# A change to a kernel

A Trainium2 kernel in raw Bass. Each change is traced through the code before it is run; then its result is given, and at the end why.

## The inputs

From the reference program:

~~~python
D_MODEL = 1024
BATCH = 1
SEQ = 256
DEPTH = 1
DEC_BATCH = 8
DEC_SEQ = 8
PAST_LEN = 2048
PAGE_SIZE = 128
MIX_WIDTH = D_MODEL
POOL_WIDTH = MIX_WIDTH // 2
POOL_WINDOWS = (2, 4, 8, 16)
POOL_GROUPS = len(POOL_WINDOWS)
POOL_GROUP_DIM = POOL_WIDTH // POOL_GROUPS
POOL_MAX = max(POOL_WINDOWS)
DN_WIDTH = MIX_WIDTH - POOL_WIDTH
DN_HEAD_DIM = 128
DN_HEADS = DN_WIDTH // DN_HEAD_DIM
CONV_W = 4
DN_CHUNK = 64
IN_WIDTH = POOL_WIDTH + 4 * DN_WIDTH + 2 * DN_HEADS
N_EXPERTS = 32
TOP_K = 4
D_FF = D_MODEL
SWIGLU_LIMIT = 7.0
SWIGLU_ALPHA = 1.702
MOE_BLOCK = 128
PLE_DIM = 256
NORM_EPS = 1e-6
kernel_name = "hybrid_pool_gdn_moe_ple_step"
~~~

The reference program's inputs, by name, type and shape:

~~~text
x_prompt: float32 [1, 256, 1024]
x_sample: float32 [8, 8, 1024]
state_pool: float32 [1, 8, 15, 512]
state_conv: float32 [1, 8, 3, 1536]
state_ssm: float32 [1, 8, 4, 128, 128]
p_prompt: float32 [1, 1, 256, 256]
p_sample: float32 [1, 8, 8, 256]
ln_mix: float32 [1, 1024]
w_in: float32 [1, 1024, 2568]
pool_w: float32 [1, 4, 128, 128]
pool_scale: float32 [1, 512]
conv_w: float32 [1, 4, 1536]
a_log: float32 [1, 4]
dt_bias: float32 [1, 4]
dn_norm: float32 [1, 128]
w_out: float32 [1, 1024, 1024]
ln_moe: float32 [1, 1024]
router_w: float32 [1, 1024, 32]
router_b: float32 [1, 32]
w_gate: float32 [1, 32, 1024, 1024]
b_gate: float32 [1, 32, 1024]
w_up: float32 [1, 32, 1024, 1024]
b_up: float32 [1, 32, 1024]
w_down: float32 [1, 32, 1024, 1024]
b_down: float32 [1, 32, 1024]
ln_ple: float32 [1, 1024]
w_ple_gate: float32 [1, 1024, 1024]
w_ple: float32 [1, 256, 1024]
final_norm: float32 [1024]
~~~

## The kernel

This version passes the check below. Parts that the changes do not touch are left out, as marked.

~~~python
from contextlib import ExitStack
import concourse.bass as bass
from concourse import mybir
F32 = mybir.dt.float32
I32 = mybir.dt.int32
BF16 = mybir.dt.bfloat16
ALU = mybir.AluOpType
ACT = mybir.ActivationFunctionType
AX_X = mybir.AxisListType.X
P = 128
D_MODEL = 1024
KT = D_MODEL // P
SEQ = 256
DB, DS = 8, 8
NSAMP = DB * DS
T = SEQ + NSAMP
TILES = [(0, P), (P, P), (SEQ, NSAMP)]
NT = len(TILES)
# ... lines 19 to 21 left out
PH = max(WINDOWS) - 1
HEADS = 4
CONV = 4
CH = CONV - 1
QKV_T = 3 * HEADS
# ... lines 27 to 47 left out
QEW = (CH + SEQ) + DB * (CH + DS)
LEVELS = 7
OV_MAX = (T * TOPK - 1) // CAP
# ... lines 51 to 67 left out
def trunk_kernel(nc, d, o):
    with ExitStack() as ctx:
# ... lines 70 to 75 left out
        H = sb("h_region", [P, QKV_T * T])
        HT = sb("ht_region", [P, KT * T])
        Q = sb("q_region", [P, QKV_T * QEW])
# ... lines 79 to 99 left out
        PS = ctx.enter_context(nc.psum_tensor("ps", [P, 8, 512], F32))
        x3 = X[:, :].rearrange("p (t d) -> p t d", t=NT)
        h3 = H[:, 0:NT * D_MODEL].rearrange("p (t d) -> p t d", t=NT)
        ct = H[:, :].rearrange("p (c t) -> p c t", c=QKV_T)
        hT = HT[:, :].rearrange("p (k t) -> p k t", k=KT)
        qe = Q[:, :].rearrange("p (c t) -> p c t", c=QKV_T)
        ue = U[:, :].rearrange("p (c t) -> p c t", c=PG)
        zT = Z[:, 0:PG * T].rearrange("p (c t) -> p c t", c=PG)
        ptmp2 = Z[:, PG * T:PG * T + UEW]
# ... lines 109 to 134 left out
        oss = sm(150, 4)
        sqb = [X[:, 0:T], X[:, T:2 * T]]
        rnb = [X[:, o_:o_ + T] for o_ in (640, 2304, 2624)]
# ... lines 138 to 151 left out
        kN = Q[:, 0:1536].rearrange("p (t h d) -> p t h d", t=NT, h=HEADS)
        vN = Q[:, 1536:3072].rearrange("p (t h d) -> p t h d", t=NT, h=HEADS)
        S1 = Q[:, 3072:3584].rearrange("p (h d) -> p h d", h=HEADS)
        kqS = Q[:, 3584:4096].rearrange("p (h t) -> p h t", h=HEADS)
# ... lines 156 to 159 left out
        s0 = ring[:, 7, :].rearrange("p (b h e) -> p b h e", b=DB, h=HEADS)
# ... lines 161 to 168 left out
        gbuf, ubuf, sbuf_, hidf = (Q[:, i * 1024:(i + 1) * 1024] for i in range(4))
        hidT = hidf.rearrange("p (k s) -> p k s", k=KT)
        ybuf = U[:, 0:1024]
        Ssel = U[:, 1024:1408].rearrange("p (t s) -> p t s", t=NT)
        Sgat = U[:, 1408:1792].rearrange("p (t s) -> p t s", t=NT)
        SgT = [H[:, 3072 + 384 * b:3456 + 384 * b].rearrange("p (t s) -> p t s", t=NT) for b in range(2)]
        bias3 = Z[0:3 * E, 0:1536].bitcast(BF16)
        biases = [bias3[:, m * FF:(m + 1) * FF] for m in range(3)]
        bias_f = ring[0:3 * E, 4, 0:3072]
        def rt(i):
            return Q[:, 1024 + i * 96:1120 + i * 96].rearrange("p (t e) -> p t e", t=NT)
        logT = Q[0:E, 0:T]
        Lg, gtm, eqm, cum, sel, exq = (rt(i) for i in range(6))
        m8 = Q[:, 1700:1724].rearrange("p (t e) -> p t e", t=NT)
        ngt = Q[:, 1724:1727]
        den = Q[:, 1727:1730]
        cnt = Q[:, 1730:1762]
        flg = Q[:, 1762:1826].rearrange("p (e b) -> p e b", b=2)
        pos = Q[:, 1826:1890]
        evec = Q[:, 1890:1954].rearrange("p (e b) -> p e b", b=2)
        ovec = Q[:, 1954:2018].rearrange("p (e b) -> p e b", b=2)
        ove_f = Q[:, 2018:2018 + OV_SLOTS]
        cmp_ = Q[:, 2048:2048 + OV_SLOTS * 64].rearrange("p (j x) -> p j x", j=OV_SLOTS)
        wple = ring[:, 0, 0:2048].rearrange("p (k f) -> p k f", k=2)
        pin = ring[:, 1, 0:768].rearrange("p (t f) -> p t f", t=NT)
        pT = ring[:, 1, 1024:1024 + 2 * T].rearrange("p (k t) -> p k t", k=2)
        wpg = ring[:, 2:4, :].rearrange("p s (k f) -> p (s k) f", k=4)
        ppb = ring[:, 4, 0:3072].rearrange("p (t f) -> p t f", t=NT)
        sg3 = Q[:, 0:3072].rearrange("p (t f) -> p t f", t=NT)
# ... lines 198 to 228 left out
        d_ready = sem("d_ready")
        v_step = sem("v_step")
        a_step = sem("a_step")
        g_step = sem("g_step")
        v_mark = sem("v_mark")
# ... lines 234 to 240 stand in the diff
            + [f"ss2{t}" for t in ORDER] + ["exq"] + [f"ss3{t}" for t in range(NT)] + [f"ss4{t}" for t in range(NT)])}
        g_ready = sem("g_ready")
        small_zero = sem("small_zero")
        inv_ready = sem("inv_ready")
        root_ready = sem("root_ready")
# ... lines 246 to 252 left out
        s0_stored = sem("s0_stored")
# ... lines 254 to 267 left out
        def use(name, bank):
            uses[name] = (bank, fills[bank])
            fills[bank] += 1
        rr = [0]
        def nxt(name, banks=range(8)):
            banks = list(banks)
            use(name, banks[rr[0] % len(banks)])
            rr[0] += 1
        for n in ["vec", "sc", "sp"] + [f"hT{t}{hf}" for t in range(NT) for hf in range(2)] + ["ba"]:
            nxt(n)
        for b in IN_ORDER[:2]:
            for c in range(4):
                nxt(f"pr{4 * b + c}")
        nxt("gcs")
        nxt("egs")
# ... lines 283 to 289 stand in the diff
        for t in range(NT):
# ... lines 291 to 300 stand in the diff
                nxt(f"P{s}{t}")
            for t in ts:
                if s < LEVELS - 1 and (t < 2 or s < 2):
                    nxt(f"Q{s}{t}")
                nxt(f"QT{s}{t}")
# ... lines 306 to 319 stand in the diff
            for n, b in (("ga", 6), ("gb", 7), ("xta", 6), ("xtb", 7), ("sgt", 6)):
                use(f"{n}{r_}", b)
            bases.append([n - 13 * MID * r_ for n in fills])
            for b in (6, 7):
                fills[b] += 13 * MID
            for t in range(NT):
                for hf in range(2):
                    use(f"sc{r_}{t}{hf}", 6 + hf)
        use("pT0", 0), use("pT1", 1)
        for n in ([f"pp{t}{hf}" for t in range(NT) for hf in range(2)]
                  + [f"tT{t}{hf}" for t in range(NT) for hf in range(2)]
                  + [f"pg{t}{hf}" for t in range(NT) for hf in range(2)]):
            nxt(n)
        def bank(name):
            return PS[:, uses[name][0], :]
# ... lines 335 to 338 left out
        def is_filled(eng, name):
            b, k = uses[name]
            eng.wait_ge(filled[b], k + 1)
# ... lines 342 to 344 left out
        def fsem(name):
            return filled[uses[name][0]]
# ... lines 347 to 364 left out
        def _(sp):
# ... lines 366 to 391 left out
            sp.dma_start(s0, d["state_ssm"][0].rearrange("b h d e -> d b h e")).then_inc(s0_in, 16)
# ... lines 393 to 400 left out
            is_drained(sp, "oT0")
# ... lines 402 to 405 left out
            is_drained(sp, "oT2"), is_drained(sp, "oT1")
# ... lines 407 to 409 left out
            sp.wait_ge(v_mark, VM["split"])
            load_chunk(sp, 4, 0, chunk_in[4])
            for c in range(5, 8):
                if c < 7:
                    is_filled(sp, "op11")
                else:
                    sp.wait_ge(s0_stored, 16)
# ... lines 417 to 430 left out
            sp.wait_ge(v_mark, VM["table"])
# ... lines 432 to 457 left out
            for t, (t0, n) in enumerate(TILES):
                sp.wait_ge(v_mark, VM[f"yout{t}"])
# ... lines 460 to 465 left out
        def _(pool):
# ... lines 467 to 484 left out
            step(g.affine_select(out=sv, in_=sv, compare_op=ALU.is_ge, fill=0.0, base=0,
                                 pattern=[[-DS, DB], [0, DS]], channel_multiplier=1))
            step(g.affine_select(out=sv, in_=sv, compare_op=ALU.is_ge, fill=0.0, base=DS - 1,
# ... lines 488 to 490 left out
            v0 = lmask[:, 0, :].rearrange("p (b h s) -> p b h s", h=2, s=1)[:, :, 1, :]
            step(g.affine_select(out=v0, in_=v0, compare_op=ALU.not_equal, fill=1.0, base=0,
                                 pattern=[[-2, P // 2], [0, 1]], channel_multiplier=1))
            for s in range(1, LEVELS):
# ... lines 495 to 498 left out
                step(g.affine_select(out=vs, in_=vs, compare_op=ALU.is_ge, fill=0.0, base=-z,
                                     pattern=[[-2 * z, nb], [0, z]], channel_multiplier=1))
                step(g.affine_select(out=vs, in_=vs, compare_op=ALU.is_ge, fill=0.0, base=2 * z - 1,
# ... lines 502 to 531 left out
            is_filled(pool, "kqs")
            for h in range(HEADS):
                step(g.tensor_tensor(s0[:, :, h, :], s0[:, :, h, :],
                                     egs[:, h, :].unsqueeze(2).broadcast_to([P, DB, P]), ALU.mult), g_ready)
            is_drained(pool, "v2")
            is_drained(pool, f"QT20")
            is_filled(pool, "o2")
            for h in range(HEADS):
                if h:
                    is_filled(pool, f"ns{h - 1}b")
                step(g.tensor_tensor(vmask, vN[0:NSAMP, 2, h, :].unsqueeze(1).broadcast_to([NSAMP, DB, P]),
                                     seg[:, 0:NSAMP:DS].unsqueeze(2).broadcast_to([NSAMP, DB, P]), ALU.mult), vmasked)
        @block.scalar
        def _(act):
# ... lines 546 to 561 left out
            copy(vecs[:, :], bank("vec")[:, 0:77], "vec")
            act.wait_ge(ext_zero, PG + QKV_T)
            is_filled(act, "sc")
            scv = bank("sc")[:, 0:QKV_T * DB * CH].rearrange("p (c b r) -> p c b r", c=QKV_T, b=DB)
# ... lines 566 to 569 left out
            spv = bank("sp")[:, 0:PG * DB * PH].rearrange("p (c b r) -> p c b r", c=PG, b=DB)
# ... lines 571 to 573 left out
            def silu_conv(c):
                act.wait_ge(acc_ready, convord[c] + 1)
                step(a.activation(ct[:, c, :], ct[:, c, :], ACT.Silu), ct_ready)
            def square(i):
                if i >= 2:
                    is_filled(act, f"ss{i - 2}")
                step(a.activation(sqb[i % 2], ct[:, NORMED[i], :], ACT.Square), sq_ready)
            def evacuate(c):
                name = f"pr{c}"
                is_filled(act, name)
                src = bank(name)
                if c >= 16:
                    step(a.activation(zT[:, c - 16, :], src[:, 0:T], ACT.Silu), dsem(name), uses[name][1] + 1)
                    return
                v, cc, hist = (ue, c, PH) if c < 4 else (qe, c - 4, CH)
                step(a.activation(prompt_cols(v, cc, hist), src[:, 0:SEQ], ACT.Copy))
                step(a.activation(sample_cols(v, cc, hist), src[:, SEQ:T].rearrange("p (b s) -> p b s", b=DB),
                                  ACT.Copy), dsem(name), uses[name][1] + 1)
            act.wait_ge(v_mark, VM["ba"])
# ... lines 593 to 595 left out
            act.wait_ge(v_mark, VM["sp_in"])
            step(a.activation(tmp12[:, :, :], tmp12[:, :, :], ACT.Exp, scale=-1.0))
            step(a.activation(tmp12[:, :, :], tmp12[:, :, :], ACT.Ln, bias=1.0), a_mark, AM["lg"])
            prev = []
            for b in IN_ORDER[:2]:
                for c in range(4 * b, 4 * b + 4):
                    evacuate(c)
# ... lines 603 to 608 left out
            act.wait_ge(v_mark, VM["gcs"])
# ... lines 610 to 613 left out
            step(a.activation(egs[:, :, :], bank("egs")[:, 0:HEADS * DB].rearrange("p (h b) -> p h b", h=HEADS),
                              ACT.Exp), dsem("egs"), uses["egs"][1] + 1)
            for i in range(8):
                evacuate(VU[i])
                if 1 <= i <= 4:
                    silu_conv(7 + i)
                if i:
                    root(rnb[(i - 1) % 3])
                if i + 2 < 8:
# ... lines 623 to 631 stand in the diff
                copy(outrow[0:CH, i * 512:(i + 1) * 512], bank(f"cnp{i}")[0:CH, :], f"cnp{i}")
            for i in range(3):
                copy(outrow[0:DB * CH, 1536 + i * 512:2048 + i * 512], bank(f"cns{i}")[0:DB * CH, :], f"cns{i}")
            act.dma_start(o[3][0, 0], outrow[0:CH, 0:1536]).then_inc(hist_stored, 16)
            act.dma_start(o[6][0].rearrange("b r c -> (b r) c"), outrow[0:DB * CH, 1536:3072]).then_inc(hist_stored, 16)
# ... lines 637 to 639 left out
            for t, (t0, n) in enumerate(TILES):
                act.wait_ge(v_mark, VM[f"diff{t}"])
                step(a.activation(scratch[t][0], scratch[t][0], ACT.Exp), a_mark, AM[f"E{t}"])
            for t, (t0, n) in enumerate(TILES):
                copy(kN[0:n, t], bank(f"kN{t}")[0:n, :].rearrange("p (h d) -> p h d", h=HEADS), f"kN{t}")
            for t, (t0, n) in enumerate(TILES):
                copy(vN[0:n, t], bank(f"vN{t}")[0:n, :].rearrange("p (h d) -> p h d", h=HEADS), f"vN{t}")
            for t in ORDER:
                root(tmp12[0:TILES[t][1], t, :])
            act.wait_ge(v_mark, VM["S2"])
            act.dma_start(o[4][0, 0].rearrange("h d e -> d h e"), S1).then_inc(ssm_stored, 16)
            for t in ORDER:
                t0, n = TILES[t]
                act.wait_ge(v_mark, VM[f"x2{t}"])
# ... lines 654 to 666 stand in the diff
            NSTEP = 8
            def turns(lo, hi, base):
                with act.Fori(lo, hi) as i:
                    for half in range(2):
                        n0 = [0]
# ... lines 672 to 692 left out
            act.wait_ge(v_mark, VM["table"])
# ... lines 694 to 717 left out
            copy(pT[:, 0, :], bank("pT0")[:, 0:T], "pT0")
            copy(pT[:, 1, :], bank("pT1")[:, 0:T], "pT1")
            for t, (t0, n) in enumerate(TILES):
                act.wait_ge(v_mark, VM[f"moe{t}"])
# ... lines 722 to 724 left out
            for t, (t0, n) in enumerate(TILES):
                for hf in range(2):
                    copy(ppb[0:n, t, hf * 512:(hf + 1) * 512], bank(f"pp{t}{hf}")[0:n, :], f"pp{t}{hf}")
            def final_square(t):
                t0, n = TILES[t]
                act.wait_ge(v_mark, VM[f"y{t}"])
                step(a.activation(h3[0:n, t, :], x3[0:n, t, :], ACT.Square, accum_out=ss[0:n, t:t + 1]),
                     a_mark, AM[f"ss4{t}"])
            for t, (t0, n) in enumerate(TILES):
                for hf in range(2):
                    nm = f"pg{t}{hf}"
                    is_filled(act, nm)
                    step(a.activation(sg3[0:n, t, hf * 512:(hf + 1) * 512], bank(nm)[0:n, :], ACT.Sigmoid),
# ... lines 738 to 743 left out
        def _(pe):
            mm = nc.tensor.matmul
            seen = [0] * 8
            def fill(name):
                b, k = uses[name]
                assert k == seen[b], (name, k, seen[b])
                seen[b] += 1
                can_fill(pe, name)
                return PS[:, b, :]
            def tr(out, in_):
                n = in_.shape[0]
                return nc.tensor.transpose(out, in_, ident[0:n, 0:n])
            pe.wait_ge(consts, 1)
            pe.wait_ge(vecs_in, 16 * 6)
            tr(fill("vec")[:, 0:77], vrows).then_inc(fsem("vec"), 1)
            pe.wait_ge(hist_in, 32)
            ps = fill("sc")
            for c in range(QKV_T):
                last = tr(ps[:, c * 24:(c + 1) * 24], st_conv[:, c * P:(c + 1) * P])
            last.then_inc(fsem("sc"), 1)
            ps = fill("sp")
            for c in range(PG):
                last = tr(ps[:, c * 120:(c + 1) * 120], st_pool[:, c * P:(c + 1) * P])
            last.then_inc(fsem("sp"), 1)
            def transposes(prefix, ready=None, order=range(NT)):
                for t in order:
                    t0, n = TILES[t]
                    if ready:
                        pe.wait_ge(v_mark, VM[f"{ready}{t}"])
                    for hf in range(2):
                        ps = fill(f"{prefix}{t}{hf}")
                        for k in range(4):
                            c0 = (hf * 4 + k) * P
                            last = tr(ps[:, k * n:(k + 1) * n], h3[0:n, t, c0:c0 + P])
                        last.then_inc(fsem(f"{prefix}{t}{hf}"), 1)
# ... lines 779 to 784 left out
            ps = fill("ba")
# ... lines 786 to 789 left out
            last.then_inc(fsem("ba"), 1)
            def project(c):
                i = IN_ORDER.index(c // 4)
                if c % 4 == 0:
                    pe.wait_ge(win_in[i], 16)
                w = ring[:, i, :].rearrange("p (k c) -> p k c", k=KT)
                name = f"pr{c}"
                ps = fill(name)
                for k in range(KT):
                    last = mm(ps[:, 0:T], w[:, k, (c % 4) * P:(c % 4 + 1) * P], hT[:, k, :],
                              start=(k == 0), stop=(k == KT - 1))
                last.then_inc(fsem(name), 1)
                if c % 4 == 3:
                    is_filled(pe, name)
                    pe.nop().then_inc(win_used, 1)
            for b in IN_ORDER[:2]:
                for c in range(4):
                    project(4 * b + c)
            pe.wait_ge(consts, 3)
            pe.wait_ge(v_mark, VM["g"])
            ps = fill("gcs")
# ... lines 811 to 813 left out
            last.then_inc(fsem("gcs"), 1)
            ps = fill("egs")
            for h in range(HEADS):
                last = mm(ps[:, h * DB:(h + 1) * DB], gl[0:NSAMP, 2, h:h + 1].broadcast_to([NSAMP, P]),
                          seg[:, 0:NSAMP:DS], start=True, stop=True)
            last.then_inc(fsem("egs"), 1)
            for i in range(8):
                project(VU[i])
                ps = fill(f"ss{i}")
# ... lines 823 to 829 stand in the diff
                last = tr(ps[0:PH, c * P:(c + 1) * P], ue[:, c, SEQ:SEQ + PH])
            last.then_inc(fsem("npp"), 1)
            ps = fill("nps")
# ... lines 833 to 838 stand in the diff
                ps = fill(f"cnp{i}")
                for c in range(4):
                    last = tr(ps[0:CH, c * P:(c + 1) * P], qe[:, 4 * i + c, SEQ:SEQ + CH])
                last.then_inc(fsem(f"cnp{i}"), 1)
            for i in range(3):
                ps = fill(f"cns{i}")
                for c in range(4):
                    last = tr(ps[0:DB * CH, c * P:(c + 1) * P], clast[:, 4 * i + c, :])
                last.then_inc(fsem(f"cns{i}"), 1)
            pe.wait_ge(poolw_in, 16)
            for g in range(PG):
                pe.wait_ge(d_ready, g + 1)
                ps = fill(f"pm{g}")
                mm(ps[:, 0:SEQ], poolw[:, g, :], prompt_cols(ue, g, PH), start=True, stop=True)
                mm(ps[:, SEQ:T], poolw[:, g, :], sample_cols(ue, g, PH), start=True, stop=True
                   ).then_inc(fsem(f"pm{g}"), 1)
            def per_head(name, n, m, lhs, rhs, rows=None):
                ps = fill(name)
                for h in range(HEADS):
                    last = mm(ps[0:n, h * m:(h + 1) * m], lhs(h), rhs(h), start=True, stop=True)
                last.then_inc(fsem(name), 1)
            pe.wait_ge(norm_ready, 8)
            pe.wait_ge(ct_ready, QKV_T)
            for t, (L, one, t0, n) in enumerate(tilepart):
# ... lines 863 to 874 stand in the diff
                for b in range(DB):
                    c = SEQ + b * DS
                    last = mm(ps[:, h, :, b * DS:(b + 1) * DS], s0[:, b, h, :], ct[:, h:h + 5:4, c:c + DS],
                              start=True, stop=True)
            last.then_inc(fsem("kqs"), 1)
            for t, (t0, n) in enumerate(TILES):
                pe.wait_ge(v_mark, VM[f"U{t}"])
                ps = fill(f"T{t}")
# ... lines 883 to 888 stand in the diff
                    n = TILES[t][1]
                    sc = scratch[t]
                    if s == 1:
                        is_drained(pe, f"T{t}")
                    else:
                        is_drained(pe, f"QT{s - 1}{t}")
                    per_head(f"P{s}{t}", n, n, lambda h: sc[2][:, h, :], lambda h: sc[4][:, h, :])
                for t in ts:
# ... lines 897 to 899 left out
                    if f"Q{s}{t}" in uses:
                        per_head(f"Q{s}{t}", n, n, lambda h: sc[3][:, h, :], lambda h: sc[5][:, h, :])
                    per_head(f"QT{s}{t}", n, n, lambda h: sc[5][:, h, :], lambda h: sc[3][:, h, :])
                if s == 2:
                    is_drained(pe, "kqs")
                    for nm, q in (("R2k", 1), ("R2q", 0)):
                        ps = fill(nm)
                        for h in range(HEADS):
                            last = tr(ps[0:NSAMP, h * P:(h + 1) * P], kqS[:, h, q * NSAMP:(q + 1) * NSAMP])
                        last.then_inc(fsem(nm), 1)
            pe.wait_ge(v_mark, VM["kd"])
            is_drained(pe, f"QT{LEVELS - 1}0")
            per_head("v0", P, P, lambda h: scratch[0][3][:, h, :], lambda h: vN[:, 0, h, :])
            is_drained(pe, "R2k"), is_drained(pe, "QT22")
            per_head("v2", NSAMP, P, lambda h: scratch[2][3][:, h, :], lambda h: vN[0:NSAMP, 2, h, :])
            is_drained(pe, "v0")
            per_head("S1", P, P, lambda h: kN[:, 0, h, :], lambda h: vN[:, 0, h, :])
            per_head("o0", P, P, lambda h: scratch[0][1][:, h, :], lambda h: vN[:, 0, h, :])
            is_drained(pe, "S1")
            per_head("kS1", P, P, lambda h: ct[:, 4 + h, P:SEQ], lambda h: S1[:, h, :])
            is_drained(pe, "v2")
            per_head("o2", NSAMP, P, lambda h: scratch[2][1][:, h, :], lambda h: vN[0:NSAMP, 2, h, :])
            per_head("qS1", P, P, lambda h: ct[:, h, P:SEQ], lambda h: S1[:, h, :])
            is_drained(pe, "kS1"), is_drained(pe, f"QT{LEVELS - 1}1")
            per_head("v1", P, P, lambda h: scratch[1][3][:, h, :], lambda h: vN[:, 1, h, :])
            def turn_outputs(t):
                t0, n = TILES[t]
                pe.wait_ge(v_mark, VM[f"rs{t}"])
                ps = fill(f"oT{t}")
                for h in range(HEADS):
                    last = tr(ps[:, h * n:(h + 1) * n], oN[t][0:n, h, :])
                last.then_inc(fsem(f"oT{t}"), 1)
            def state_update(h):
                pe.wait_ge(vmasked, h + 1)
                for q in range(2):
                    nm = f"ns{h}{'ab'[q]}"
                    mm(fill(nm), kN[0:NSAMP, 2, h, :],
                       vmask[:, 4 * q:4 * q + 4, :].rearrange("p b d -> p (b d)"), start=True, stop=True
                       ).then_inc(fsem(nm), 1)
            wo = ring[:, 5:7, :].rearrange("p s (k f) -> p (s k) f", k=4)
            def output_projection(t):
                t0, n = TILES[t]
                is_drained(pe, f"oT{t}")
                for hf in range(2):
                    ps = fill(f"op{t}{hf}")
                    for k in range(KT):
                        last = mm(ps[0:n, :], hT[:, k, t0:t0 + n], wo[:, k, hf * 512:(hf + 1) * 512],
                                  start=(k == 0), stop=(k == KT - 1))
                    last.then_inc(fsem(f"op{t}{hf}"), 1)
            turn_outputs(0)
            is_drained(pe, "v1")
# ... lines 951 to 958 stand in the diff
            output_projection(0)
# ... lines 960 to 968 stand in the diff
                    is_drained(pe, f"rT{t}{hf}")
            ps = fill("lg")
            for k in range(KT):
                last = mm(ps[0:E, 0:T], wrout[:, k, :], hT[:, k, :], start=(k == 0), stop=(k == KT - 1))
            last.then_inc(fsem("lg"), 1)
            is_drained(pe, "lg")
            ps = fill("lgT")
# ... lines 976 to 981 stand in the diff
                for u in range(t):
                    mm(ps[:, t * E:(t + 1) * E], ones[:, :], sel[:, u, :], start=(u == 0), stop=False)
                mm(ps[:, t * E:(t + 1) * E], strict[:, :], sel[:, t, :], start=(t == 0), stop=True)
            for u in range(NT):
                last = mm(ps[:, NT * E:(NT + 1) * E], ones[:, :], sel[:, u, :], start=(u == 0), stop=(u == NT - 1))
            last.then_inc(fsem("rk"), 1)
# ... lines 988 to 992 left out
                    last.then_inc(sm_, 1)
            def turn(k0, fills, src):
                for hf in range(2):
                    ps, sm_ = fills(k0 + hf)
                    for k in range(4):
# ... lines 998 to 1003 stand in the diff
                gather(0, lambda k: (fill(names[k]), fsem(names[k])), None)
                is_drained(pe, names[0]), is_drained(pe, names[1])
                turn(2, lambda k: (fill(names[k]), fsem(names[k])), xg)
                ps = fill(names[4])
                for t in range(NT):
                    last = tr(ps[:, t * P:(t + 1) * P], Sgat[:, t, :])
                last.then_inc(fsem(names[4]), 1)
# ... lines 1011 to 1014 left out
            def turns(lo, hi, base):
                with pe.Fori(lo, hi) as i:
                    for half in range(2):
# ... lines 1018 to 1023 left out
                        def product(c0, b0, lhs, bias):
# ... lines 1025 to 1027 left out
                            for c in range(c0, c0 + CPM):
                                pe.wait_ge(chunk_in[half * CPP + c], i * 32 + 32)
                                w = slot(half * CPP + c)
                                for kk in range(2):
                                    k = (c - c0) * 2 + kk
# ... lines 1033 to 1049 left out
                        pe.wait_ge(v_mark, VM["ybuf_zero" if lo == 0 else "ybuf_zero_mid"])
# ... lines 1051 to 1058 left out
                        for t in range(NT):
                            last = tr(ps[:, t * P:(t + 1) * P], Sgat[:, t, :])
# ... lines 1061 to 1069 left out
            def run_of_pairs(r_):
                lo, hi = r_ * MID, r_ * (TURNS - MID) + MID
                first_pair(r_)
                turns(lo, hi, bases[r_])
                for b in (6, 7):
                    seen[b] += 13 * (hi - lo)
            def last_scatter(r_):
                pe.wait_ge(y_act, 2 * MID * (r_ + 1) + 1)
                scatter(lambda t, hf: (fill(f"sc{r_}{t}{hf}"), fsem(f"sc{r_}{t}{hf}")), SgT[1])
# ... lines 1079 to 1085 left out
            pe.wait_ge(v_mark, VM["table"])
            n_ov = pe.value_load(ov_n[0:1, 0:1], min_val=0, max_val=OV_MAX)
            with pe.Fori(0, OV_GROUPS) as grp:
                with pe.If(grp * OV_PER < n_ov):
                    with pe.Fori(0, OV_PER) as jj:
                        j = grp * OV_PER + jj
                        with pe.If(j < n_ov):
# ... lines 1093 to 1096 left out
                            def ovproduct(c0, b0, lhs, bias):
# ... lines 1098 to 1100 left out
                                for c in range(c0, c0 + 2):
                                    pe.wait_ge(ovch_in[c], j * 16 + 16)
                                    w = ring[:, c, :].rearrange("p (k f) -> p k f", k=4)
                                    for kk in range(4):
                                        k = (c - c0) * 4 + kk
# ... lines 1106 to 1120 left out
                            for k, ts in ((6, (0, 1)), (7, (2,))):
                                ps, sm_ = ovaux(k)
                                for q, t in enumerate(ts):
                                    last = tr(ps[:, q * P:(q + 1) * P], Sgat[:, t, :])
# ... lines 1125 to 1130 left out
            pe.wait_ge(v_mark, VM["sel_mid"])
# ... lines 1132 to 1135 left out
            for k in range(2):
                ps = fill(f"pT{k}")
                for t, (t0, n) in enumerate(TILES):
                    last = tr(ps[:, t0:t0 + n], pin[0:n, t, k * P:(k + 1) * P])
                last.then_inc(fsem(f"pT{k}"), 1)
            last_scatter(1)
            is_drained(pe, "pT0"), is_drained(pe, "pT1")
            for t, (t0, n) in enumerate(TILES):
                for hf in range(2):
# ... lines 1145 to 1148 left out
                    last.then_inc(fsem(f"pp{t}{hf}"), 1)
            transposes("tT", "h3")
            pe.wait_ge(wpg_in, 16)
            for t, (t0, n) in enumerate(TILES):
                is_drained(pe, f"tT{t}0"), is_drained(pe, f"tT{t}1")
                for hf in range(2):
                    cs = slice(hf * 512, (hf + 1) * 512)
                    ps = fill(f"pg{t}{hf}")
                    for k in range(KT):
                        last = mm(ps[0:n, :], hT[:, k, t0:t0 + n], wpg[:, k, cs], start=(k == 0), stop=(k == KT - 1))
                    last.then_inc(fsem(f"pg{t}{hf}"), 1)
        @block.vector
        def _(dve):
# ... lines 1162 to 1165 left out
            def mark(ins, name):
                marked[0] += 1
                assert VM[name] == marked[0], (name, VM[name], marked[0])
                ins.then_inc(v_mark, 1)
                dve.wait_ge(v_mark, marked[0])
            def drain(ins, name):
                step(ins, dsem(name), uses[name][1] + 1)
# ... lines 1173 to 1188 left out
            def evac_hT(prefix, ln, order=range(NT)):
                for t in order:
                    t0, n = TILES[t]
                    for hf in range(2):
# ... lines 1193 to 1195 left out
                        drain(v.tensor_tensor(hT[:, hf * 4:hf * 4 + 4, t0:t0 + n],
                                              bank(name)[:, 0:4 * n].rearrange("p (k t) -> p k t", k=4), w,
# ... lines 1198 to 1201 left out
            bav = bank("ba")[:, 0:24].rearrange("p (t c) -> p t c", t=NT)
            dve.wait_ge(smalls_in, 64)
            for t, (t0, n) in enumerate(TILES):
                step(v.tensor_tensor(tmp12[0:n, t, :], bav[0:n, t, HEADS:2 * HEADS], dtb[0:n, :], ALU.add))
                ins = v.tensor_copy(beta[0:n, t, :], bav[0:n, t, 0:HEADS])
                drain(ins, "ba") if t == NT - 1 else step(ins)
            mark(v.tensor_scalar(gl[:, :, :], tmp12[:, :, :], 0.0, None, ALU.max), "ba")
            mark(v.scalar_tensor_tensor(out=tmp12[:, :, :], in0=tmp12[:, :, :], scalar=-1.0, in1=tmp12[:, :, :],
                                        op0=ALU.mult, op1=ALU.max), "sp_in")
            def conv(c):
# ... lines 1212 to 1214 left out
                for out, col in ((ct[:, c, 0:SEQ], lambda j: qe[:, c, j:j + SEQ]),
                                 (ct[:, c, SEQ:T].rearrange("p (b s) -> p b s", b=DB),
                                  lambda j: sample_cols(qe, c, CH, j))):
                    step(v.tensor_scalar(out, col(0), vec("conv_w", c), None, ALU.mult))
                    for j in range(1, CONV):
                        ins = v.scalar_tensor_tensor(out=out, in0=col(j), scalar=vec("conv_w", j * QKV_T + c),
                                                     in1=out, op0=ALU.mult, op1=ALU.add)
                        step(ins, acc_ready if j == CONV - 1 and len(out.shape) == 3 else None)
            dve.wait_ge(a_mark, AM["lg"])
# ... lines 1224 to 1227 left out
            mark(v.tensor_scalar(gl[:, :, :], gl[:, :, :], -1.0, None, ALU.mult), "g")
# ... lines 1229 to 1231 left out
            for t, (t0, n) in enumerate(TILES):
                step(v.tensor_copy(gc[0:n, t, :], bank("gcs")[0:n, t * 4:t * 4 + 4]))
                ins = v.tensor_copy(egl[0:n, t, :], bank("gcs")[0:n, 12 + t * 4:16 + t * 4])
                drain(ins, "gcs") if t == NT - 1 else step(ins)
            mark(v.tensor_tensor(kdec[:, :, :], egl[:, :, :], gc[:, :, :], ALU.subtract), "gcs")
            for i in range(8 + 1):
                if i < 8:
                    f = float(P) if NORMED[i] < 4 else 1.0
                    is_filled(dve, f"ss{i}")
                    drain(v.tensor_scalar(rnb[i % 3], bank(f"ss{i}")[:, 0:T], f, f * EPS, ALU.mult, ALU.add), f"ss{i}")
# ... lines 1242 to 1244 left out
                if i:
# ... lines 1246 to 1248 left out
                    step(v.tensor_tensor(ct[:, c, :], ct[:, c, :], rnb[(i - 1) % 3], ALU.mult), norm_ready)
# ... lines 1250 to 1252 left out
            is_filled(dve, "npp"), is_filled(dve, "nps")
            for c, w in enumerate(WINDOWS):
# ... lines 1255 to 1258 left out
                u0 = ue[:, c, PH:PH + w]
                step(v.tensor_tensor(u0, ptmp[:, PH:PH + w], u0, ALU.subtract))
# ... lines 1261 to 1267 left out
            for g in range(PG):
                is_filled(dve, f"pm{g}")
                drain(v.tensor_scalar(hT[:, g, :], bank(f"pm{g}")[:, 0:T], vec("pool_scale", g), None, ALU.mult), f"pm{g}")
            def ps4(name, n, m):
                return bank(name)[0:n, 0:HEADS * m].rearrange("p (h t) -> p h t", h=HEADS)
            for t, (t0, n) in enumerate(TILES):
                D = scratch[t][0]
                is_filled(dve, f"G{t}")
                drain(v.tensor_tensor(D, ps4(f"G{t}", n, n), over(gc[0:n, t, :], HEADS, n), ALU.subtract), f"G{t}")
                mark(v.tensor_scalar(D, D, 0.0, None, ALU.min), f"diff{t}")
            for t, (L, one, t0, n) in enumerate(tilepart):
                D, At, N, Um, Tm, Pm = scratch[t]
                dve.wait_ge(a_mark, AM[f"E{t}"])
                step(v.tensor_tensor(D, D, heads(L[0:n, 0:n], n), ALU.mult))
                is_filled(dve, f"kk{t}")
                drain(v.tensor_tensor(N, ps4(f"kk{t}", n, n), D, ALU.mult), f"kk{t}")
                is_filled(dve, f"qk{t}")
                drain(v.tensor_tensor(At, ps4(f"qk{t}", n, n), D, ALU.mult), f"qk{t}")
# ... lines 1286 to 1296 stand in the diff
                    n = TILES[t][1]
                    is_filled(dve, f"P{s}{t}")
                    drain(v.tensor_tensor(scratch[t][5], ps4(f"P{s}{t}", n, n), heads(lmask[0:n, s, 0:n], n), ALU.mult),
                          f"P{s}{t}")
                for t in ts:
                    n = TILES[t][1]
                    for nm, m in ((f"Q{s}{t}", 4), (f"QT{s}{t}", 3)):
                        if nm in uses:
                            is_filled(dve, nm)
                            drain(v.tensor_tensor(scratch[t][m], scratch[t][m], ps4(nm, n, n), ALU.subtract), nm)
                if s == 3:
                    is_drained(dve, "vN2")
# ... lines 1309 to 1311 left out
                    drain(v.tensor_tensor(vN[0:NSAMP, 2], vN[0:NSAMP, 2], oN[2], ALU.subtract), "R2k")
                    is_filled(dve, "R2q")
                    drain(v.tensor_tensor(qS2, ps4("R2q", NSAMP, P), over(egc[0:NSAMP, 2, :], HEADS, P), ALU.mult),
                          "R2q")
                if s == 4:
                    for t, (t0, n) in enumerate(TILES):
                        is_drained(dve, f"kN{t}")
                        ins = v.tensor_tensor(kN[0:n, t], kN[0:n, t], over(kdec[0:n, t, :], HEADS, P), ALU.mult)
                        mark(ins, "kd") if t == NT - 1 else step(ins)
            def new_value(t, name):
                n = TILES[t][1]
                is_filled(dve, name)
                drain(v.tensor_tensor(vN[0:n, t], ps4(name, n, P), over(beta[0:n, t, :], HEADS, P), ALU.mult), name)
# ... lines 1325 to 1332 left out
            def output_scale(t):
# ... lines 1334 to 1336 left out
                mark(v.tensor_tensor(oN[t][0:n], oN[t][0:n], over(tmp12[0:n, t, :], HEADS, P), ALU.mult), f"rs{t}")
            def output_turned(t):
                t0, n = TILES[t]
                is_filled(dve, f"oT{t}")
                is_drained(dve, "pr19")
                drain(v.scalar_tensor_tensor(out=hT[:, 4:8, t0:t0 + n], in0=ps4(f"oT{t}", P, n),
                                             scalar=vec("dn_norm"), in1=zT[:, :, t0:t0 + n],
                                             op0=ALU.mult, op1=ALU.mult), f"oT{t}")
            new_value(0, "v0")
            is_filled(dve, "S1")
            drain(v.tensor_copy(S1, ps4("S1", P, P)), "S1")
            new_value(2, "v2")
            E1, T1 = scratch[1][0], scratch[1][4]
            is_filled(dve, "kS1")
            is_drained(dve, "vN1")
            step(v.tensor_tensor(E1, ps4("kS1", P, P), over(egc[:, 1, :], HEADS, P), ALU.mult))
            drain(v.tensor_tensor(vN[:, 1], vN[:, 1], E1, ALU.subtract), "kS1")
            is_filled(dve, "o0")
            drain(v.tensor_copy(oN[0], ps4("o0", P, P)), "o0")
            output_norm(0)
            is_filled(dve, "qS1")
            drain(v.tensor_tensor(T1, ps4("qS1", P, P), over(egc[:, 1, :], HEADS, P), ALU.mult), "qS1")
            new_value(1, "v1")
            output_scale(0)
            is_filled(dve, "o2")
            drain(v.tensor_tensor(oN[2], ps4("o2", NSAMP, P), qS2, ALU.add), "o2")
            output_norm(2)
            is_filled(dve, "o1")
            drain(v.tensor_tensor(oN[1], ps4("o1", P, P), T1, ALU.add), "o1")
# ... lines 1366 to 1370 left out
            step(v.tensor_tensor(S1, S1, over(egl[:, 1, :], HEADS, P), ALU.mult))
            is_filled(dve, "S2")
            mark(v.tensor_tensor(S1, S1, ps4("S2", P, P), ALU.add), "S2")
            drain(v.tensor_copy(oss[:, 0:1], bank("S2")[:, 0:1]), "S2")
            def state_add(h):
                dve.wait_ge(g_ready, PG + h + 1)
                for q in range(2):
                    nm = f"ns{h}{'ab'[q]}"
# ... lines 1379 to 1387 stand in the diff
                for hf in range(2):
                    nm = f"op{t}{hf}"
                    is_filled(dve, nm)
                    xs = x3[0:n, t, hf * 512:(hf + 1) * 512]
                    drain(v.tensor_tensor(xs, bank(nm)[0:n, :], xs, ALU.add), nm)
                mark(v.memset(H[64:P, 2048:3072], 0.0) if t == 2 else v.memset(small[:, 159:160], 0.0), f"x2{t}")
            def second_norm(t):
# ... lines 1395 to 1397 left out
                mark(v.tensor_scalar(h3[0:n, t, :], x3[0:n, t, :], rstd[0:n, t:t + 1], None, ALU.mult), f"h2{t}")
# ... lines 1399 to 1402 left out
            for lo, hi in ((E, 3 * E), (2 * E, 3 * E)):
                for p0 in range(lo, hi, E):
                    rows = slice(p0, p0 + E)
                    step(v.tensor_tensor(bias_f[rows], bias_f[rows], bias3[rows], ALU.subtract))
                    ins = v.tensor_copy(bias3[rows], bias_f[rows])
                    mark(ins, "split") if lo == 2 * E else step(ins)
            add_projection(2)
# ... lines 1410 to 1419 stand in the diff
                ins = v.tensor_copy(Lg[0:n, t, :], bank("lgT")[0:n, t * E:(t + 1) * E])
                drain(ins, "lgT") if t == NT - 1 else step(ins)
            for t in range(NT):
                step(v.max(m8[:, t, :], Lg[:, t, :]))
            mark(v.tensor_tensor(exq[:, :, :], Lg[:, :, :], m8[:, :, 0:1].broadcast_to([P, NT, E]), ALU.subtract), "m8")
            kth = m8[:, :, TOPK - 1:TOPK].broadcast_to([P, NT, E])
# ... lines 1426 to 1433 left out
            step(v.tensor_tensor(sel[:, :, :], gtm[:, :, :], eqm[:, :, :], ALU.add))
            mark(v.memset(sel[NSAMP:P, NT - 1, :], 0.0), "sel")
            dve.wait_ge(a_mark, AM["exq"])
            step(v.tensor_tensor(exq[:, :, :], exq[:, :, :], sel[:, :, :], ALU.mult))
# ... lines 1438 to 1440 left out
            mark(v.tensor_tensor(gate[:, 0:E, :].rearrange("p e t -> p t e"), exq[:, :, :],
                                 den.unsqueeze(2).broadcast_to([P, NT, E]), ALU.mult), "gates")
            is_filled(dve, "rk")
            rkv = bank("rk")[:, 0:NT * E].rearrange("p (t e) -> p t e", t=NT)
            rankv = rank[:, 0:E, :].rearrange("p e t -> p t e")
            step(v.scalar_tensor_tensor(out=exq[:, :, :], in0=rkv, scalar=1.0, in1=sel[:, :, :],
                                        op0=ALU.add, op1=ALU.mult))
            step(v.tensor_scalar(rankv, exq[:, :, :], -1.0, None, ALU.add))
            drain(v.tensor_copy(cnt, bank("rk")[:, NT * E:(NT + 1) * E]), "rk")
# ... lines 1450 to 1460 left out
            def scaled_turn(name, k0):
                w = vec("ln_moe", k0, 4).unsqueeze(2).broadcast_to([P, 4, P])
                return (xgT[:, k0:k0 + 4, :], name.rearrange("p (k s) -> p k s", k=4), w, ALU.mult)
            def first_pair(r_):
                e = 4 * MID * r_
# ... lines 1466 to 1471 stand in the diff
                mark(v.memset(ybuf, 0.0), "ybuf_zero_mid" if r_ else "ybuf_zero")
                is_filled(dve, f"sgt{r_}")
            first_pair(0)
            for bi, off in enumerate(OV_OFF):
                step(v.tensor_scalar(flg[:, :, bi], cnt, float(off), None, ALU.is_gt))
# ... lines 1477 to 1490 left out
            mark(v.tensor_copy(ov_n[:, :], pos[:, 63:64]), "table")
# ... lines 1492 to 1535 left out
            def add_y(r_):
                for t, (t0, n) in enumerate(TILES):
                    for hf in range(2):
                        nm = f"sc{r_}{t}{hf}"
                        is_filled(dve, nm)
                        xs = x3[0:n, t, hf * 512:(hf + 1) * 512]
                        drain(v.tensor_tensor(xs, bank(nm)[0:n, :], xs, ALU.add), nm)
                    if r_:
                        mark(v.memset(small[:, 159:160], 0.0), f"moe{t}")
# ... lines 1545 to 1594 left out
            for t, (t0, n) in enumerate(TILES):
                dve.wait_ge(a_mark, AM[f"ss3{t}"])
                rsqrt_of(rstd[0:n, t:t + 1], ss[0:n, t:t + 1], 1.0 / D_MODEL)
                mark(v.tensor_scalar(h3[0:n, t, :], x3[0:n, t, :], rstd[0:n, t:t + 1], None, ALU.mult), f"h3{t}")
            evac_hT("tT", "ln_ple")
            for t, (t0, n) in enumerate(TILES):
                for hf in range(2):
# ... lines 1602 to 1605 left out
                    ins = v.tensor_tensor(x3[0:n, t, cs], x3[0:n, t, cs], sg3[0:n, t, cs], ALU.add)
                    mark(ins, f"y{t}") if hf else step(ins)
# ... lines 1608 to 1634 left out
~~~

## The check

Each version is built for the chip and then run in the instruction-level simulator with its race detector on. The run must end, and the outputs must be finite and agree with the reference within bounds. A version can fail by a data race, a semaphore race, a deadlock, NaN or inf, wrong values, a read of memory that it has not written, or a refusal by the build. The simulator fills memory that was never written with NaN and refuses most reads of bytes that still belong to an earlier tile.

## Change 1, to the kernel above

~~~diff
--- before.py
+++ after.py
@@ -234,7 +234,7 @@
         a_mark = sem("a_mark")
         VM = {n: i + 1 for i, n in enumerate(
             ["ba", "sp_in", "g", "gcs"] + [f"diff{t}" for t in range(NT)] + [f"U{t}" for t in range(NT)]
-            + ["kd", "rs0", "rs2", "rs1", "S2", "x20", "h20", "split", "x22", "h22", "x21", "h21", "S0", "m8", "sel", "gates", "ybuf_zero", "table",
+            + ["kd", "rs0", "rs2", "rs1", "S2", "x20", "h20", "split", "x22", "h22", "x21", "h21", "m8", "sel", "gates", "S0", "ybuf_zero", "table",
                "sel_mid", "ybuf_zero_mid"] + [f"moe{t}" for t in range(NT)] + [f"h3{t}" for t in range(NT)] + [f"y{t}" for t in range(NT)] + [f"yout{t}" for t in range(NT)])}
         AM = {n: i + 1 for i, n in enumerate(
             ["ss", "exps", "ea", "lg", "gexp"] + [f"E{t}" for t in range(NT)]
@@ -283,7 +283,7 @@
         for i in range(8):
             nxt(f"pr{VU[i]}")
             nxt(f"ss{i}")
-        for n in ["pr16", "pr17", "npp", "nps", "pr18", "pr19", "cnp0", "cnp1", "cnp2", "cns0", "cns1", "cns2"]:
+        for n in ["pr16", "npp", "nps", "pr17", "pr18", "pr19", "cnp0", "cnp1", "cnp2", "cns0", "cns1", "cns2"]:
             nxt(n)
         for g in range(PG):
             nxt(f"pm{g}")
@@ -291,10 +291,8 @@
             nxt(f"G{t}")
             nxt(f"kk{t}")
             nxt(f"qk{t}")
-        for n in [f"kN{t}" for t in range(NT)] + [f"vN{t}" for t in range(NT)] + ["kqs"]:
+        for n in ["kqs", "T0", "kN0", "kN1", "kN2", "T1", "vN0", "vN1", "vN2", "T2"]:
             nxt(n)
-        for t in range(NT):
-            nxt(f"T{t}")
         for s in range(1, LEVELS):
             ts = [t for t in range(NT) if t < 2 or s < 3]
             for t in ts:
@@ -306,14 +304,13 @@
             if s == 2:
                 nxt("R2k")
                 nxt("R2q")
-        for n in ["v0", "v2", "S1", "o0", "kS1", "o2", "qS1", "v1", "oT0", "o1", "oT2", "S2", "ns0a", "ns0b",
-                  "ns1a", "ns1b", "op00", "op01", "oT1", "op20", "op21", "op10", "op11",
-                  "ns2a", "ns2b", "ns3a", "ns3b"]:
+        for n in ["v0", "v2", "S1", "o0", "kS1", "o2", "qS1", "v1", "oT0", "o1", "oT2", "S2",
+                  "op00", "op01", "oT1", "op20", "op21", "op10", "op11"]:
             nxt(n)
         for t in ORDER:
             for hf in range(2):
                 nxt(f"rT{t}{hf}")
-        for n in ["lg", "lgT", "rk"]:
+        for n in ["ns0a", "ns0b", "ns1a", "ns1b", "lg", "lgT", "ns2a", "ns2b", "rk", "ns3a", "ns3b"]:
             nxt(n)
         bases = []
         for r_ in range(2):
@@ -623,9 +620,9 @@
                     square(i + 2)
             root(rnb[7 % 3])
             evacuate(16)
-            evacuate(17)
             copy(outrow[0:PH, 3072:3584], bank("npp")[0:PH, :], "npp")
             copy(outrow[0:NSAMP, 3584:4096], bank("nps")[0:NSAMP, :], "nps")
+            evacuate(17)
             evacuate(18)
             evacuate(19)
             for i in range(3):
@@ -654,13 +651,14 @@
                 step(a.activation(h3[0:n, t, :], x3[0:n, t, :], ACT.Square, accum_out=ss[0:n, t:t + 1]),
                      a_mark, AM[f"ss2{t}"])
                 root(rstd[0:n, t:t + 1])
-            act.wait_ge(v_mark, VM["S0"])
-            act.dma_start(o[7][0].rearrange("b h d e -> d b h e"), s0).then_inc(s0_stored, 16)
             is_filled(act, "lg")
             step(a.activation(logT, bank("lg")[0:E, 0:T], ACT.Identity, bias=rb), dsem("lg"), uses["lg"][1] + 1)
             act.wait_ge(v_mark, VM["m8"])
             step(a.activation(exq[:, :, :], exq[:, :, :], ACT.Exp), a_mark, AM["exq"])
             def first_pair(r_):
+                if r_ == 0:
+                    act.wait_ge(v_mark, VM["S0"])
+                    act.dma_start(o[7][0].rearrange("b h d e -> d b h e"), s0).then_inc(s0_stored, 16)
                 copy(xg[:, 0:512], bank(f"ga{r_}"), f"ga{r_}")
                 copy(xg[:, 512:1024], bank(f"gb{r_}"), f"gb{r_}")
                 copy(SgT[0][:, :, :], bank(f"sgt{r_}")[:, 0:384].rearrange("p (t s) -> p t s", t=NT), f"sgt{r_}")
@@ -823,7 +821,6 @@
                 pe.wait_ge(sq_ready, i + 1)
                 mm(ps[:, 0:T], ones[:, :], sqb[i % 2], start=True, stop=True).then_inc(fsem(f"ss{i}"), 1)
             project(16)
-            project(17)
             pe.wait_ge(packed, QKV_T + PG)
             ps = fill("npp")
             for c in range(PG):
@@ -833,6 +830,7 @@
             for c in range(PG):
                 last = tr(ps[0:NSAMP, c * P:(c + 1) * P], ulast[:, c, :])
             last.then_inc(fsem("nps"), 1)
+            project(17)
             project(18)
             project(19)
             for i in range(3):
@@ -863,12 +861,6 @@
                 per_head(f"G{t}", n, n, lambda h: gl[0:n, t, h:h + 1].broadcast_to([n, n]), lambda h: L[0:n, 0:n])
                 per_head(f"kk{t}", n, n, lambda h: ct[:, 4 + h, t0:t0 + n], lambda h: ct[:, 4 + h, t0:t0 + n])
                 per_head(f"qk{t}", n, n, lambda h: ct[:, 4 + h, t0:t0 + n], lambda h: ct[:, h, t0:t0 + n])
-            for pre, c0 in (("kN", 4), ("vN", 8)):
-                for t, (t0, n) in enumerate(TILES):
-                    ps = fill(f"{pre}{t}")
-                    for h in range(HEADS):
-                        last = tr(ps[0:n, h * P:(h + 1) * P], ct[:, c0 + h, t0:t0 + n])
-                    last.then_inc(fsem(f"{pre}{t}"), 1)
             ps = fill("kqs").rearrange("p (h q t) -> p h q t", h=HEADS, q=2)
             pe.wait_ge(s0_in, 16)
             for h in range(HEADS):
@@ -883,6 +875,13 @@
                 for h in range(HEADS):
                     last = tr(ps[0:n, h * n:(h + 1) * n], scratch[t][3][:, h, :])
                 last.then_inc(fsem(f"T{t}"), 1)
+                if t < 2:
+                    pre, c0 = (("kN", 4), ("vN", 8))[t]
+                    for u, (u0, m) in enumerate(TILES):
+                        ps = fill(f"{pre}{u}")
+                        for h in range(HEADS):
+                            last = tr(ps[0:m, h * P:(h + 1) * P], ct[:, c0 + h, u0:u0 + m])
+                        last.then_inc(fsem(f"{pre}{u}"), 1)
             for s in range(1, LEVELS):
                 ts = [t for t in range(NT) if t < 2 or s < 3]
                 for t in ts:
@@ -951,8 +950,6 @@
             per_head("o1", P, P, lambda h: scratch[1][1][:, h, :], lambda h: vN[:, 1, h, :])
             turn_outputs(2)
             per_head("S2", P, P, lambda h: kN[:, 1, h, :], lambda h: vN[:, 1, h, :])
-            state_update(0)
-            state_update(1)
             pe.wait_ge(wout_in, 32)
             for g in range(PG):
                 is_drained(pe, f"pm{g}")
@@ -960,9 +957,9 @@
             turn_outputs(1)
             output_projection(2)
             output_projection(1)
-            state_update(2)
-            state_update(3)
             transposes("rT", "h2", ORDER)
+            state_update(0)
+            state_update(1)
             pe.wait_ge(smalls_in, 64)
             for t in range(NT):
                 for hf in range(2):
@@ -976,6 +973,7 @@
             for t, (t0, n) in enumerate(TILES):
                 last = tr(ps[0:n, t * E:(t + 1) * E], logT[:, t0:t0 + n])
             last.then_inc(fsem("lgT"), 1)
+            state_update(2)
             pe.wait_ge(v_mark, VM["sel"])
             ps = fill("rk")
             for t in range(NT):
@@ -998,6 +996,7 @@
                         c0 = (hf * 4 + k) * P
                         last = tr(ps[:, k * P:(k + 1) * P], src[:, c0:c0 + P])
                     last.then_inc(sm_, 1)
+            state_update(3)
             pe.wait_ge(v_mark, VM["split"])
             def first_pair(r_):
                 names = [f"{n}{r_}" for n in ("ga", "gb", "xta", "xtb", "sgt")]
@@ -1286,11 +1285,11 @@
                 step(v.tensor_tensor(N, N, over(beta[0:n, t, :], HEADS, n), ALU.mult))
                 step(v.tensor_tensor(Pm, N, heads(lmask[0:n, 0, 0:n], n), ALU.mult))
                 mark(v.tensor_tensor(Um, heads(ident[0:n, 0:n], n), Pm, ALU.subtract), f"U{t}")
+            is_filled(dve, "kqs")
+            drain(v.tensor_copy(kqS, bank("kqs").rearrange("p (h t) -> p h t", h=HEADS)), "kqs")
             for t, (t0, n) in enumerate(TILES):
                 is_filled(dve, f"T{t}")
                 drain(v.tensor_copy(scratch[t][4], ps4(f"T{t}", n, n)), f"T{t}")
-            is_filled(dve, "kqs")
-            drain(v.tensor_copy(kqS, bank("kqs").rearrange("p (h t) -> p h t", h=HEADS)), "kqs")
             for s in range(1, LEVELS):
                 ts = [t for t in range(NT) if t < 2 or s < 3]
                 for t in ts:
@@ -1379,9 +1378,7 @@
                     is_filled(dve, nm)
                     sv = s0[:, 4 * q:4 * q + 4, h, :]
                     drain(v.tensor_tensor(sv, sv, ps4(nm, P, P), ALU.add), nm)
-            state_add(0)
             output_turned(1)
-            state_add(1)
             def add_projection(t):
                 t0, n = TILES[t]
                 dve.wait_ge(xagain_in[t], 16)
@@ -1410,10 +1407,9 @@
             second_norm(2)
             add_projection(1)
             second_norm(1)
-            state_add(2)
-            state_add(3)
-            mark(v.memset(oss[:, 0:1], 0.0), "S0")
             evac_hT("rT", "ln_moe", ORDER)
+            state_add(0)
+            state_add(1)
             step(v.memset(Lg[:, :, :], 0.0))
             is_filled(dve, "lgT")
             for t, (t0, n) in enumerate(TILES):
@@ -1466,6 +1462,10 @@
                 a1, a2, a3 = select(None, None, 0, rank[:, e:e + 2, :], gate[:, e:e + 2, :], ident3[:, e:e + 2])
                 step(run(a1)), step(run(a2))
                 mark(run(a3), "sel_mid") if r_ else step(run(a3), pair_sel)
+                if r_ == 0:
+                    state_add(2)
+                    state_add(3)
+                    mark(v.memset(oss[:, 0:1], 0.0), "S0")
                 for nm, k0 in ((f"xta{r_}", 0), (f"xtb{r_}", 4)):
                     is_filled(dve, nm)
                     drain(v.tensor_tensor(*scaled_turn(bank(nm), k0)), nm)
~~~

### Trace

1. The hunks in order.
- VM: "S0" moves from before "m8" to after "gates".
- Bank names: npp and nps go before pr17. kqs goes first, with T0, T1, T2 interleaved among kN and vN. The eight ns fills move behind rT and interleave with lg, lgT, rk.
- ScalarE: evacuate(17) goes after the npp/nps copies. The s0 store and its S0 wait move into first_pair(0).
- PE: project(17) after nps. kN/vN transposes go inside the T loop. state_update(0), (1) go after rT, (2) after lgT, (3) after rk.
- DVE: the kqs drain goes before T. state_add(0), (1) go after evac rT. state_add(2), (3) and the S0 mark go inside first_pair(0).

2. VM numbering. DVE marks in program order are "m8", "sel", "gates", then first_pair(0) with `mark(v.memset(oss[:, 0:1], 0.0), "S0")`, then "ybuf_zero", then "table". The list reads `"m8", "sel", "gates", "S0", "ybuf_zero", "table"`. For r_=1 the S0 branch is skipped and "sel_mid", "ybuf_zero_mid" follow. `assert VM[name] == marked[0]` holds.

3. PE fill order against `uses`. PE emits pr16, npp, nps, pr17, pr18, pr19, and the list agrees. Next it emits kqs, T0, kN0..2, T1, vN0..2, T2, and the list agrees. After rT it emits ns0a, ns0b, ns1a, ns1b, lg, lgT, ns2a, ns2b, rk, ns3a, ns3b, which also agrees. The assert in `fill` holds.

4. Does pr17 behind npp hang? PE waits `packed` before npp. The packing lines are left out, but pr17 feeds only zT and not ue or qe. ScalarE does evacuate(16), copies npp and nps, then evacuates 17, the same sequence as PE. No cycle shows in the printed lines.

5. Do the interleaved T fills hang? Number kqs=0, T0=1, kN0..2=2..4, T1=5, vN0..2=6..8, T2=9. vN2 reuses the kqs bank, which DVE drains right after the U marks. T2 reuses T0's bank, drained by `drain(v.tensor_copy(scratch[t][4], ...` for t=0. DVE reaches T1 after T0, and kN0..2 use banks last held by G/kk/qk fills, drained before the U1 mark. This closes without a cycle.

6. Is kqS written too early over qe? kqS is Q[:, 3584:4096], inside the qe area of chunks 10 and 11. DVE writes it after `is_filled(dve, "kqs")`. The kqs fill follows cnp2 and cns2 in PE order, and the Trainium skill's TensorE page has matmuls completing in program order. The qe readers on PE are therefore done.

7. Deadlock around S0. ScalarE first_pair(0) waits S0. DVE needs ns2a..ns3b, which PE issues before first_pair(0). rk is eighth after ns0a and reuses its bank, drained by state_add(0). ns3a and ns3b reuse the banks of ns0b and ns1a, also drained by state_add(0) and (1). Pool's vmask for h=3 waits `is_filled(pool, "ns2b")`, and PE issues ns2b before it waits for "sel". DVE reaches "sel" without needing ns2. No cycle shows. The S0 mark also precedes the xta drains, and ScalarE copies ga only afterwards.

8. Are the operands of state_update still alive at the new places? It reads `kN[0:NSAMP, 2, h, :]`. `kN = Q[:, 0:1536].rearrange("p (t h d) -> p t h d", ...)`, so t=2 begins at column 1024:
- h=0: Q[0:64, 1024:1152]
- h=1: Q[0:64, 1152:1280]
- h=2: Q[0:64, 1280:1408]
- h=3: Q[0:64, 1408:1536]

The router buffers are rt(i) = `Q[:, 1024 + i * 96:1120 + i * 96]`: Lg 1024:1120, gtm 1120:1216, eqm 1216:1312, cum 1312:1408, sel 1408:1504, exq 1504:1600. The question is whether each head's read precedes the router write over it.

9. Heads 0 and 1. `step(v.memset(Lg[:, :, :], 0.0))` comes after state_add(0) and (1) on DVE. Those wait for ns0a..ns1b filled, so the reads of 1024:1280 are complete. Lg and gtm, and eqm up to column 1280, are safe. logT is Q[0:32, 0:320], which holds kN for t=0 only; the S1 matmul read that long before, and logT needs lg, later in PE order. Closed.

10. Head 2. PE issues state_update(2) after lgT. DVE waits only for lgT, then m8, exq, and the lines that produce gtm and eqm. Those lines are left out, but eqm is read by `sel = gtm + eqm`, so eqm is written before the "sel" mark. Columns 1280:1312 belong both to eqm and to kN h=2. DVE has no wait on ns2a or ns2b before that write; its first later PE wait is `is_filled(dve, "rk")`, which follows "sel". PE's waits for head 2 are `vmasked` 3 and the bank drains, and none holds DVE back. The read and the write are unordered.

11. Head 3, fully in printed lines. PE waits `VM["sel"]`, fills rk, then issues state_update(3), reading Q[0:64, 1408:1536]. DVE writes `sel[:, :, :]` over 1408:1504 before that mark, so the matmul receives selection masks instead of keys for 96 of 128 columns, and exq data in the other 32. That alone gives a wrong state update.
After "sel", DVE writes exq with `exq * sel` while PE may be reading columns 1504:1536. After `is_filled(dve, "rk")` it writes exq again through `out=exq[:, :, :]`. The rk semaphore is raised by a matmul that comes before ns3a in PE order, so it covers no read of head 3. The first DVE wait that covers ns3 is in state_add(3), inside first_pair(0), later still. The writes at Q[0:64, 1504:1536] are unordered with PE's reads.

12. Could some other wait restore order? ScalarE's AM["exq"] depends on m8, not on ns2 or ns3. Pool's `vmasked` orders Pool to PE only. DVE's drain steps wait on DVE's own increments. None is caused by completion of ns2b or ns3b ahead of the writes in steps 10 and 11.

13. Remaining places. s0 in ring slot 7 is kept by `sp.wait_ge(s0_stored, 16)` before chunk 7, and the store follows the S0 mark. The region of vmask is set in a left-out line, so its longer life cannot be judged. The finding does not need it.

14. Ranking. Nothing printed points to a build refusal or a hang. The unordered overlap of DVE router writes with PE reads of kN heads 2 and 3 in Q exists on every schedule and is met while the router runs, before outputs are compared. The clobbered keys of head 3 would also spoil the sample state, but only at comparison. The forecast is a data race on Q between PE's late state_update reads and the DVE writes of eqm and exq.

Verdict before the run: it fails with a data race (chance of passing: 3 in 100).

### Result

The version failed with a data race.

~~~text
RaceCondition: Single-core race (core 0)
WRITE(q_region) without proper synchronization with prior op READ(q_region) which is PE instruction #692, but this WRITE is only synchronized with PE instructions through #690.
Prior Instruction I-2676 :  PE Matmult wait:S[drained0]>=18 out=[dt.float32@ps_set:[[4096, 128], [1, 512]]] in=[dt.float32@u_region_set+512:[[1820, 64], [1, 512]], dt.float32@q_region_set+1280:[[4164, 64], [1, 128]]] start_tensor_calc=True stop_tensor_calc=True tile_size=(64, 128) tile_position=(0, 0)  update:S[filled0]++1
Current Instruction I-4697 : DVE TensorTensor wait:S[v_step]>=152 out=[dt.float32@q_region_set+1216:[[4164, 128], [1, 96]]] in=[dt.float32@q_region_set+1024:[[4164, 128], [1, 96]], dt.float32@q_region_set+1703:[[4164, 128], [8, 3], [0, 32]]] op=AluOpType.is_equal  update:S[v_step]++1
~~~

## Trying a fix

Step 10 found it: `I-4697` is DVE's `is_equal` into `eqm` (+1216, 96 columns), and `I-2676`, PE #692, reads head 2's key at +1280. PE sync ends at #690. Heads 2 and 3 must finish before `exq`, whose first write precedes "m8".

~~~diff
--- before.py
+++ after.py
@@ -311,5 +311,5 @@
             for hf in range(2):
                 nxt(f"rT{t}{hf}")
-        for n in ["ns0a", "ns0b", "ns1a", "ns1b", "lg", "lgT", "ns2a", "ns2b", "rk", "ns3a", "ns3b"]:
+        for n in ["ns0a", "ns0b", "ns1a", "ns1b", "lg", "lgT", "ns2a", "ns2b", "ns3a", "ns3b", "rk"]:
             nxt(n)
         bases = []
@@ -975,4 +975,5 @@
             last.then_inc(fsem("lgT"), 1)
             state_update(2)
+            state_update(3)
             pe.wait_ge(v_mark, VM["sel"])
             ps = fill("rk")
@@ -997,5 +998,4 @@
                         last = tr(ps[:, k * P:(k + 1) * P], src[:, c0:c0 + P])
                     last.then_inc(sm_, 1)
-            state_update(3)
             pe.wait_ge(v_mark, VM["split"])
             def first_pair(r_):
@@ -1416,4 +1416,6 @@
                 ins = v.tensor_copy(Lg[0:n, t, :], bank("lgT")[0:n, t * E:(t + 1) * E])
                 drain(ins, "lgT") if t == NT - 1 else step(ins)
+            state_add(2)
+            state_add(3)
             for t in range(NT):
                 step(v.max(m8[:, t, :], Lg[:, t, :]))
@@ -1464,6 +1466,4 @@
                 mark(run(a3), "sel_mid") if r_ else step(run(a3), pair_sel)
                 if r_ == 0:
-                    state_add(2)
-                    state_add(3)
                     mark(v.memset(oss[:, 0:1], 0.0), "S0")
                 for nm, k0 in ((f"xta{r_}", 0), (f"xtb{r_}", 4)):
~~~

DVE now waits for `ns3b` before `m8`, `exq`, `eqm` and `sel` are written, and before the first selection writes `Ssel` over the `vmask` columns in U, a likely second race. `ns3a` and `ns3b` reuse the banks of `ns0a` and `ns0b`, `rk` that of `ns1a`, all drained earlier; bank totals and mark order stay. What remains is a left-out load queued behind `s0_stored`, or an unprinted writer of U. Chance of passing: 85 in 100.

The patched version passed the check.

The pass confirms that both late heads now finish before DVE writes over their keys, without a hang; the patched version was not run on a chip. The patch cures the fault. It gives up head 3's place behind `rk` and the overlap of updates 2 and 3 with selection. The "S0" mark and store stay late. The forecast's `vmask` overlap with `Ssel` was a guess at a left-out line, and the operand in the message contradicts it, as shown below. Head 2 also need not finish before `exq`: its columns end at 1408, so it only has to finish before the write of `eqm`. Only head 3 shares columns with `exq`.

## Why change 1 failed

The rule comes from the code and the message: a write over another engine's operand needs a wait that covers the operand's last read. The Trainium skill's overview calls unsynchronised access between engines a real hazard.

Before the change all four `state_add` calls preceded `step(v.memset(Lg[:, :, :], 0.0))`, so DVE had waited for every ns fill. A chip is harmed: PE waits for "sel" before it reads head 3's keys, which are overwritten by then. That outcome was not run.

The trace in hindsight. Step 10 decided it, and it holds. It rested on left-out lines for the writer of eqm; the message supplies it. Step 11 holds for head 3, but an earlier write counts too: the `exq` subtraction that carries "m8" already covers 1504:1536, so waiting only before "sel" would be too late. In the patched version rk is the tenth fill after ns0a, no longer the eighth as in step 7, and takes ns1a's bank. Steps 4 and 13 left the packing lines and vmask open. The message shows 512 columns of u_region from +512 as the other operand. The keys at +1280 are head 2's, and `S[filled0]` names bank 0. Counted through the printed `nxt` calls from 0, ns2a is fill 143 in bank 7 and ns2b is fill 144 in bank 0. So #692 is ns2b, which reads vmask from its column 512, and vmask starts at U column 0, under ybuf and clear of Ssel. The zeroing of ybuf follows all `state_add` calls in both versions. The patched version's pass supports steps 5 and 7, no hang.

To carry over. When matmuls are moved later past another phase on a reused SBUF region, compute the column range of each delayed operand and find, for each later writer of those columns, the wait that covers the delayed read.
